# A change to a kernel

A Trainium2 kernel in raw Bass. Each change is traced through the code before it is run; then its result is given, and at the end why.

## The inputs

From the reference program:

~~~python
D_MODEL = 1024
BATCH = 1
SEQ = 512
DEPTH = 1
N_MEM = 256
EPS = 1e-6
GLA_HEADS = 4
GLA_DK = D_MODEL // (2 * GLA_HEADS)
GLA_DV = D_MODEL // GLA_HEADS
GLA_RANK = 16
GLA_GATE_NORM = 16.0
GLA_CHUNK = 64
DSA_HEADS = 8
DSA_KV_HEADS = 2
DSA_HD = D_MODEL // DSA_HEADS
IDX_HEADS = 8
IDX_DIM = 64
TOPK_MAX = 256
Q_BLOCK = 128
REL_BUCKETS = 32
REL_MAX_DIST = 128
X_HEADS = 4
X_HD = D_MODEL // X_HEADS
N_BRANCH = 3
SPLIT_SIZES = (
    GLA_HEADS * GLA_DK,
    GLA_HEADS * GLA_DK,
    GLA_HEADS * GLA_DV,
    GLA_RANK,
    GLA_HEADS * GLA_DV,
    DSA_HEADS * DSA_HD,
    DSA_KV_HEADS * DSA_HD,
    DSA_KV_HEADS * DSA_HD,
    IDX_HEADS * IDX_DIM,
    IDX_DIM,
    IDX_HEADS,
    DSA_HEADS * DSA_HD,
    X_HEADS * X_HD,
    X_HEADS * X_HD,
    N_BRANCH * D_MODEL,
)
W_IN_COLS = 11352
DEPTH_2 = 2
N_A_LAYERS = DEPTH_2 // 2
N_B_LAYERS = DEPTH_2 - N_A_LAYERS
HEAD_DIM = 64
ROPE_THETA = 10000.0
MLSTM_HEADS = 4
MLSTM_DQK = MLSTM_DV // 2
MLSTM_CHUNK = 64
def setup_inputs(seed=0):
    out = dict(first_inputs(seed))
    for name, value in second_inputs(seed + 1).items():
        if name != "x":
            out[name + "_2"] = value
    return out
def setup_inputs(seed=0):
    import zlib
    import numpy as np
    out = dict(_drawn_inputs(seed))
    spreads = {}
    factors = {'g_mem': 5.444,
     'g_mem_2': 3.64,
     'sinks_b_2': 27.334,
     'b_gla_a': 3.147,
     'g_gla': 2.872,
     'g_mlstm_out_2': 3.06,
     'g_kv_2': 8.0}
    for name, (base, spread) in spreads.items():
        noise = np.random.default_rng([zlib.crc32(name.encode()), seed]).standard_normal(out[name].shape)
        drawn = base * np.exp(spread * noise) if base else spread * noise
        out[name] = __import__('jax').numpy.asarray(drawn.astype(out[name].dtype))
    for name, factor in factors.items():
        out[name] = (out[name] * factor).astype(out[name].dtype)
    return out
~~~

## The kernel

This version passes the check below. Parts that the changes do not touch are left out, as marked.

~~~python
import math
from contextlib import ExitStack
import numpy as np
import concourse.bass as bass
from concourse import mybir
F32 = mybir.dt.float32
F32R = mybir.dt.float32r
I32 = mybir.dt.int32
U32 = mybir.dt.uint32
ALU = mybir.AluOpType
ACT = mybir.ActivationFunctionType
AX = mybir.AxisListType
P = 128
D = 1024
T = 512
NT = T // P
KT = D // P
C = 256
# ... lines 19 to 21 left out
GLA_H, GLA_DK, GLA_DV, GLA_RANK, GLA_NORM = 4, 128, 256, 16, 16.0
# ... lines 23 to 37 left out
O_XQ, O_XZ, O_GATES = 6232, 7256, 8280
K_ID, K_U64, K_U128, K_ONE, K_SWA, K_DCM, K_LCM, K_HOT, K_INV = (
    0, 128, 256, 384, 512, 768, 896, 1024, 1408)
K_ALL = 1440
V_PRE, V_MEM, V_GLA, V_MIX0, V_FFN0, V_KV, V_MIX1, V_FFN1, V_MEM0, V_MEM1 = (
    0, 8, 16, 18, 26, 34, 42, 50, 58, 66)
# ... lines 44 to 49 stand in the diff
PI_IN = 3.1415925
def swa_columns():
    order = []
    for block in range(SW_H // 2):
# ... lines 54 to 57 left out
def slots():
    out = []
    def full(w, col, r0=0, rt=KT, n=C):
        out.append([(w, r0, rt, col, n, 0)])
    def run(w, col, n, **k):
        for c in range(0, n, C):
            full(w, col + c, **k)
    out.append([("w_in", 0, KT, O_IK, 64, 0), ("w_in", 0, KT, O_IK, 64, 64),
                ("w_in", 0, KT, O_GA, 16, 128), ("w_in", 0, KT, O_IW, 8, 144)])
    run("w_in", O_IQ, 512)
    run("w_in", O_GQ, 512)
# ... lines 69 to 77 stand in the diff
    run("w_in", O_DZ, 1024)
    for c in range(4):
        full("w_in", O_GATES + D + C * c)
        full("w_dsa_out", C * c)
    run("w_mem_kv", 0, 2048)
    run("w_in", O_XQ, 1024)
# ... lines 84 to 113 left out
class Waits:
    def __init__(self, eng, chain):
        self.eng, self.chain, self.at, self.links = eng, chain, {}, 0
    def next(self, sem, by=1):
        self.at[sem.name] = self.at.get(sem.name, 0) + by
        self.eng.wait_ge(sem, self.at[sem.name])
    def link(self, instruction):
        self.links += 1
        instruction.then_inc(self.chain, 1)
        self.eng.wait_ge(self.chain, self.links)
def build(nc, stream, x_in, mem_in, mem2_in, consts, cols, gposts, wup, gmlb, pos_in, line, out):
    ctx = ExitStack()
    with ctx:
# ... lines 127 to 130 left out
            def place(tensor, at, shape, dt=F32):
                with ExitStack() as inner:
                    if at:
                        inner.enter_context(nc.sbuf_tensor(f"before_{tensor}", [P, int(at * 256)], F32))
                    return inner.enter_context(nc.sbuf_tensor(tensor, shape, dt))
# ... lines 136 to 141 left out
        K = sb("K", [P, K_ALL])
        V = sb("V", [P, V_COLS])
        gpost = sb("gpost", [P, D])
        small = sb("small", [P, 512])
        place, close = region("H", 32)
        hhi = place("hhi", 0, [P, KT, T], F32R)
        hlo = place("hlo", 16, [P, KT, T], F32R)
# ... lines 149 to 155 left out
        place, close = region("XR", 16)
# ... lines 157 to 161 left out
        place, close = region("R", 99)
        yhi = place("yhi", 0, [P, KT, T], F32R)
        ylo = place("ylo", 16, [P, KT, T], F32R)
        merged = place("merged", 32, [P, KT, T])
# ... lines 166 to 172 left out
        gsig = place("gsig", 52, [P, 2, T])
        gprod = place("gprod", 56, [P, 2, T])
        ikT = place("ikT", 96, [P, T])
        iq = place("iq", 32, [P, 4, T])
        relu = place("relu", 40, [P, 4, T])
        gq = place("gq", 48, [P, GLA_H, T])
        gk = place("gk", 56, [P, GLA_H, T])
        gv = place("gv", 64, [P, NT, D])
        go = place("go", 80, [P, KT, T])
        spT = place("spT", 80, [P, T])
        la = place("la", 0, [P, NT, 512])
        gkt = place("gkt", 8, [P, GLA_H, T])
        S_t = place("S_t", 0, [P, 4, GLA_H, GLA_DV])
        gktok = place("gktok", 16, [P, NT, 512])
        attm = place("attm", 24, [P, 2, GLA_H, P])
# ... lines 188 to 196 stand in the diff
        do = place("do", 80, [P, DSA_H, T])
        pt = place("pt", 0, [P, 2, 2, NT, P])
        lg = place("lg", 16, [P, 3, 2, T])
        xq = place("xq", 48, [P, 8, T])
        mk = place("mk", 64, [P, 8, M])
        mv = place("mv", 72, [P, 2, D])
# ... lines 203 to 219 left out
        at = place("at", 8, [P, NT, T])
# ... lines 221 to 246 left out
        PS = ctx.enter_context(nc.psum_tensor("PS", [P, 8, 512], F32))
# ... lines 248 to 250 left out
        ones = K[:, K_ONE:K_ONE + P]
# ... lines 252 to 257 left out
        epsv = V[:, V_EPS:V_EPS + 1]
        ss = small[:, 0:16]
        root = small[:, 16:32]
# ... lines 261 to 266 left out
        dec = small[:, 104:136].rearrange("p (h c) -> p h c", h=GLA_H)
        lgt = small[:, 136:168].rearrange("p (t g) -> p t g", t=NT)
        lex = small[:, 184:200].rearrange("p (t h) -> p t h", t=NT)
        lgf = small[:, 200:216].rearrange("p (t h) -> p t h", t=NT)
        bi = small[:, 216:280].rearrange("p (s j h) -> p s j h", s=4, j=4)
        rstd16 = small[:, 280:296]
        nsink = small[:, 296:308]
        esink = small[:, 352:360].rearrange("p (b t) -> p b t", b=2)
        part = small[:, 368:384].rearrange("p (t c) -> p t c", t=NT)
# ... lines 276 to 282 stand in the diff
            first = 2 * (m % 2)
            return [first, first + 1] + [b for b in range(KT) if b // 2 != m % 2]
        def logit_banks(u):
            return 2 * (u % 2) + (4 if u < 2 else 0)
        def score_bank(s):
            bank, at_ = ((4, 0), (5, 0), (6, 0), (5, 384))[s]
            return PS[:, bank, at_:at_ + T - s * P]
        S = {}
# ... lines 291 to 294 left out
        hi_ready = [sem(f"hi_ready{p}") for p in range(2)]
        lo_ready = [sem(f"lo_ready{p}") for p in range(2)]
        slot_used = [sem(f"slot_used{p}") for p in range(2)]
        pair_free = [sem(f"pair_free{p}") for p in range(2)]
# ... lines 299 to 305 stand in the diff
                x_new gt_turned gate_soft gate_abs gate_exp logf_ready cl_psum bi_ready lb_psum lb_ready
                lsc_psum lw_arg lw_exp at_ready num_psum hm_ready hm_root hm_done hm_turned rope_arg rope_sin
                rope_done rope_turned rot_copied ffn_a ffn_hi ffn_lo ffo_free ones_ready o_half pos_loaded x_again
# ... lines 309 to 312 left out
        def _(pe):
# ... lines 314 to 320 left out
            def slot_begin():
                pe.wait_ge(lo_ready[n % 2], n // 2 + 1)
                if m >= 2:
                    pe.wait_ge(pair_free[m % 2], m // 2)
            def gemm_features(hi, lo, groups=(0, P), tokens=T, arrival=None):
                nonlocal n, m
                slot_begin()
                p = n % 2
                for g, c in enumerate(groups):
                    for i, k in enumerate(row_order(m) if arrival is normed else range(KT)):
                        if arrival and g == 0:
                            arrival(i)
                        last = three(PS[:, 2 * (m % 2) + g, 0:tokens], i, KT,
                                     (whi[:, p, k, c:c + P], wlo[:, p, k, c:c + P]), (hi[:, k, :], lo[:, k, :]))
                last.then_inc(slot_used[p], 1)
                n, m = n + 1, m + 1
            def gemm_tokens(hi, lo, width=C, tiles=NT, arrival=None):
                nonlocal n, m
                slot_begin()
                p = n % 2
                for t in range(tiles):
                    out_ = PS[:, 2 * (m % 2) + t // 2, (t % 2) * C:(t % 2) * C + width]
                    for i, k in enumerate(row_order(m) if arrival is normed else range(KT)):
                        if arrival and t == 0:
                            arrival(i)
                        last = three(out_, i, KT, (hi[:, k, t * P:t * P + P], lo[:, k, t * P:t * P + P]),
                                     (whi[:, p, k, 0:width], wlo[:, p, k, 0:width]))
                last.then_inc(slot_used[p], 1)
                n, m = n + 1, m + 1
            def stored():
                for b in range(2):
                    pe.wait_ge(pair_free[b], (m + 1 - b) // 2)
            def all_but_last_stored():
                pe.wait_ge(pair_free[m % 2], m // 2)
# ... lines 355 to 423 left out
            def merge():
                for c in range(4):
                    gemm_features(hhi, hlo)
                    if c == 0:
                        w.next(S["y_lo"], 4)
                    gemm_features(yhi, ylo)
# ... lines 430 to 507 stand in the diff
                        vc = slice(h * GLA_DV + v * P, h * GLA_DV + v * P + P)
                        bank = 4 if h < 2 else 7
                        nc.tensor.matmul(PS[:, bank, i * P:i * P + P], gv[:, t, vc], attm[:, t % 2, h, :], start=True, stop=False)
                        if t:
                            nc.tensor.matmul(PS[:, bank, i * P:i * P + 64], S_t[:, (2 * t) % 4, h, v * P:v * P + P],
                                             gq[:, h, t * P:t * P + 64], start=False, stop=False)
# ... lines 514 to 533 stand in the diff
            def logits(u, b):
                qt, heads = u // 4, 2 * (u % 4)
                for i in range(2):
# ... lines 537 to 573 left out
            def feed_forward():
# ... lines 575 to 583 left out
                with pe.Fori(0, FFT // 2) as i:
                    for p, g, kk, mm in ((a, ga, ka, ma), (b, gb, kb, mb)):
                        pe.wait_ge(lo_ready[p], i + (kk + 1))
                        pe.wait_ge(pair_free[g], i + mm)
# ... lines 588 to 594 left out
                        last.then_inc(slot_used[p], 1)
                n, m = n + FFT, m + FFT
                for c in range(4):
# ... lines 598 to 601 left out
                    for r in range(0, FFT, KT):
# ... lines 603 to 612 left out
                        last.then_inc(slot_used[p], 1)
# ... lines 614 to 730 left out
        def _(act):
            w = Waits(act, S["act_chain"])
            n = m = 0
            def copy(out_, in_, scale=1.0, func=ACT.Copy):
                return nc.scalar.activation(out_, in_, func, scale=scale)
# ... lines 736 to 741 left out
            def pair():
                return PS[:, 2 * (m % 2):2 * (m % 2) + 2, :]
            def pair_tokens():
                return pair().rearrange("p b (u c) -> p (b u) c", u=2)
            def taken(instruction):
                nonlocal n, m
                instruction.then_inc(pair_free[m % 2], 1)
                split(n + 2)
                n, m = n + 1, m + 1
            def computed():
                act.wait_ge(slot_used[n % 2], n // 2 + 1)
            def store_features(dst, c, scale=1.0, tokens=T):
                computed()
                taken(copy(dst[:, 2 * c:2 * c + 2, :], pair()[:, :, 0:tokens], scale))
            def store_tokens(dst, c, scale=1.0, tiles=NT, func=ACT.Copy):
                computed()
                taken(copy(dst[:, :, c * C:(c + 1) * C], pair_tokens()[:, 0:tiles, :], scale, func))
            def passed(splits=True):
                nonlocal n, m
                if splits:
                    split(n + 2)
                n, m = n + 1, m + 1
            def row_roots(src, junk, tiles, out_, arrival, signal):
                for t in range(tiles):
                    arrival(t)
                    w.link(nc.scalar.activation(junk[:, t], src[:, t], ACT.Square, accum_out=ss[:, out_ + t:out_ + t + 1]))
                    nc.scalar.activation(root[:, out_ + t:out_ + t + 1], ss[:, out_ + t:out_ + t + 1], ACT.Sqrt, bias=epsv,
                                         scale=1.0 / D).then_inc(S[signal], 1)
# ... lines 770 to 802 left out
            def z_gate(c):
                computed()
                taken(copy(zbuf[:, 2 * c:2 * c + 2, :], pair(), func=ACT.Silu))
# ... lines 806 to 810 left out
            def output_upper(o, c):
                w.next(S["z_prod"])
                copy(yhi[:, 2 * c:2 * c + 2, :], o[:, 2 * c:2 * c + 2, :]).then_inc(S["y_hi"], 1)
            def merge(last=False):
                for c in range(4):
                    computed()
                    if c:
                        act.wait_ge(pair_free[(m + 1) % 2], (m + 1) // 2)
                    taken(copy(gsig[:, :, :], pair(), func=ACT.Sigmoid))
                    passed()
                    if last:
                        w.next(S["merged_ready"])
                        copy(dhi[:, 2 * c:2 * c + 2, :], merged[:, 2 * c:2 * c + 2, :]).then_inc(S["y_hi"], 1)
# ... lines 824 to 839 left out
            def memory_attention(heads, cross, dst, beside=None, slot=None):
                p_, pt_ = (xp, xpt) if cross else (xp2, xpt2)
                def exps(h):
                    for t in range(NT):
                        last = nc.scalar.activation(p_[:, h % 3, t, :],
                                                    PS[:, logit_banks(h) + t // 2, (t % 2) * C:(t % 2) * C + C], ACT.Exp,
                                                    bias=nmax[:, h % 2, t:t + 1], accum_out=psum_[:, h % 2, t:t + 1])
# ... lines 847 to 862 left out
            split(0)
            upper(V_PRE, hhi)
            split(1)
# ... lines 866 to 905 stand in the diff
                w.next(S["go_copied"])
# ... lines 907 to 919 stand in the diff
            def exps(u):
                L = (u // 4 + 1) * P
                for i in range(2):
                    last = nc.scalar.activation(lg[:, u % 3, i, 0:L], lg[:, u % 3, i, 0:L], ACT.Exp,
                                                bias=nmax[:, u % 2, i:i + 1], accum_out=psum_[:, u % 2, i:i + 1])
# ... lines 925 to 946 left out
            def feed_forward(gain):
# ... lines 948 to 955 left out
                with act.Fori(0, FFT // 2) as i:
                    act.wait_ge(slot_used[sg], i + (kg + 1))
                    copy(fs[:, :, :], PS[:, 2 * pg:2 * pg + 2, :], func=ACT.Silu).then_inc(pair_free[pg], 1)
# ... lines 959 to 962 left out
                    act.wait_ge(slot_used[su], i + (ku + 1))
# ... lines 964 to 968 left out
                for c in range(4):
                    for r in range(0, FFT, KT):
                        act.wait_ge(slot_used[n % 2], n // 2 + 1)
# ... lines 972 to 981 left out
            for c in range(4):
# ... lines 983 to 987 left out
                if c == 1:
# ... lines 989 to 993 left out
                    nc.scalar.activation(lex[:, :, :], lex[:, :, :], ACT.Ln, bias=1.0).then_inc(S["la_exp"], 1)
            w.next(S["lb_psum"])
            copy(Lb[:, :, :], PS[:, 4:8, :]).then_inc(S["lb_ready"], 1)
            for h in range(ML_H):
# ... lines 998 to 1000 left out
                for s in range(NT):
                    for j in range(s, NT):
                        js = slice(j * P, j * P + P)
                        src, bias = (at[:, s, js], 0.0) if j == s else (Lb[:, h, js], bi[:, s, j, h:h + 1])
# ... lines 1005 to 1069 left out
        def _(dve):
# ... lines 1071 to 1073 left out
            def split(s):
                if s < NS:
                    dve.wait_ge(hi_ready[s % 2], s // 2 + 1)
                    V_.tensor_tensor(wlo[:, s % 2], raw[:, s % 2], whi[:, s % 2], ALU.subtract).then_inc(lo_ready[s % 2], 1)
            def pair():
                return PS[:, 2 * (m % 2):2 * (m % 2) + 2, :]
            def passed(count=1):
                nonlocal n, m
                for _ in range(count):
                    split(n + 2)
                    n, m = n + 1, m + 1
            def stored():
                for b in range(2):
                    dve.wait_ge(pair_free[b], (m + 1 - b) // 2)
            def norm_rows(t, src, dst, at_, roots, signal):
                w.next(roots)
                w.link(V_.reciprocal(rstd[:, at_ + t:at_ + t + 1], root[:, at_ + t:at_ + t + 1]))
                V_.tensor_scalar(dst[:, t], src[:, t], rstd[:, at_ + t:at_ + t + 1], None, ALU.mult).then_inc(signal, 1)
# ... lines 1092 to 1094 left out
            def lower(gain, hi, lo, ks=None):
                for k in ks or row_order(m):
                    w.next(S["hhi_ready"])
                    V_.scalar_tensor_tensor(lo[:, k, :], PS[:, k, 0:hi.shape[2]], V[:, gain + k:gain + k + 1],
                                            hi[:, k, :], ALU.mult, ALU.subtract).then_inc(S["hlo_ready"], 1)
            def take_output(o, c, banks, free):
                dve.wait_ge(slot_used[n % 2], n // 2 + 1)
                def take(tiles):
                    return V_.tensor_tensor(o[:, tiles, c * C:(c + 1) * C], banks[:, tiles],
                                            gpost[:, c * C:(c + 1) * C].unsqueeze(1).broadcast_to([P, 2, C]), ALU.mult)
                take(slice(0, 2)).then_inc(S["o_half"], 1)
                w.next(S["o_sq"], 2)
                if c == 3:
                    V_.tensor_reduce(ss[:, 0:NT], part[:, :, :], AX.X, ALU.add).then_inc(S["o_sum"], 1)
                take(slice(2, 4)).then_inc(free, 1)
# ... lines 1110 to 1118 left out
            def residual(o, more=True):
                w.next(S["o_root"])
                w.link(V_.reciprocal(rstd[:, 0:NT], root[:, 0:NT]))
                for t in range(NT):
                    V_.scalar_tensor_tensor(X[:, t], o[:, t], rstd[:, t:t + 1], X[:, t], ALU.mult, ALU.add).then_inc(S["x_new"], 1)
# ... lines 1124 to 1127 left out
            def output_part(src, c, hi, lo_):
                w.next(S["y_hi"])
                V_.tensor_tensor(lo_, src[:, 2 * c:2 * c + 2, :], hi, ALU.subtract).then_inc(S["y_lo"], 1)
            def output_lower(o, c):
                output_part(o, c, yhi[:, 2 * c:2 * c + 2, :], ylo[:, 2 * c:2 * c + 2, :])
            def z_products(o):
                for c in range(4):
                    oc = o[:, 2 * c:2 * c + 2, :]
                    dve.wait_ge(pair_free[m % 2], m // 2 + 1)
                    V_.tensor_tensor(oc, oc, ztmp[:, :, :], ALU.mult).then_inc(S["z_prod"], 1)
                    passed()
                    output_lower(o, c)
            def merge(branch):
                nonlocal n, m
                for c in range(4):
                    mc = merged[:, 2 * c:2 * c + 2, :]
# ... lines 1144 to 1167 stand in the diff
                    sums, r = psum_[:, u % 2, 0:count], prec[:, u % 2, 0:count]
                    if sink:
                        w.link(V_.tensor_tensor(r, sums, esink[:, u % 2, :], ALU.add))
                        sums = r
                    w.link(V_.reciprocal(r, sums))
                    V_.tensor_tensor(p(u), p(u), r.unsqueeze(2).broadcast_to([P, count, p(u).shape[2]]), ALU.mult)\
# ... lines 1174 to 1192 left out
            def index_sum(qt, half):
                score = seen(qt)
                for h in range(4 * half, 4 * half + 4):
                    w.next(S["relu_ready"])
                    r_, iw = relu[:, h % 4, 0:(qt + 1) * P], iwt[:, qt, h:h + 1]
                    if h == 0:
                        last = V_.tensor_scalar(score, r_, iw, None, ALU.mult)
                    else:
                        last = V_.scalar_tensor_tensor(score, r_, iw, score, ALU.mult, ALU.add)
                    last.then_inc(S["relu_used"], 1)
                    w.next(S["relu_used"])
            def take(qt, rounds, first=False, last=False):
                if first:
                    w.next(S["score_masked"])
                for r in range(rounds):
                    w.link(V_.max(top8, seen(qt)))
                    w.link(V_.match_replace(seen(qt), top8, seen(qt), TAKEN))
                if last:
                    w.link(V_.tensor_scalar(seen(qt), seen(qt), TAKEN, NEG, ALU.not_equal, ALU.mult))
            for t in range(NT):
                norm_rows(t, X, xn, 4, S["norm_root"], S["xn_ready"])
# ... lines 1214 to 1225 stand in the diff
            for c in range(2):
# ... lines 1227 to 1295 stand in the diff
                qt, heads = u // 4, 2 * (u % 4)
                L = (qt + 1) * P
                near = min(L, C)
                l_ = lg[:, u % 3, :, 0:L]
                mask = seen(qt) if qt else dcm
                w.link(V_.tensor_tensor(l_, PS[:, logit_banks(u):logit_banks(u) + 2, 0:L], mask.unsqueeze(1).broadcast_to([P, 2, L]), ALU.add))
# ... lines 1302 to 1315 left out
            def feed_forward(gain, loads, more=True):
# ... lines 1317 to 1323 left out
                with dve.Fori(0, FFT // 2) as i:
                    dve.wait_ge(hi_ready[sg], i + (kg + 2))
                    V_.tensor_tensor(wlo[:, sg], raw[:, sg], whi[:, sg], ALU.subtract).then_inc(lo_ready[sg], 1)
                    dve.wait_ge(pair_free[pg], i + (mg + 1))
                    dve.wait_ge(slot_used[su], i + (ku + 1))
                    V_.tensor_tensor(fa[:, :, :], PS[:, 2 * pu:2 * pu + 2, :], fs[:, :, :], ALU.mult).then_inc(pair_free[pu], 1)
                    dve.wait_ge(pair_free[pu], i + ((m + 1) // 2 + 1))
                    V_.tensor_copy(small[:, 336:337], fa[:, 0, 0:1]).then_inc(S["ffn_a"], 1)
# ... lines 1332 to 1335 left out
                    V_.tensor_tensor(wlo[:, su], raw[:, su], whi[:, su], ALU.subtract).then_inc(lo_ready[su], 1)
# ... lines 1337 to 1356 left out
            V_.tensor_tensor(lgt, PS[:, 4, 0:32].rearrange("p (t g) -> p t g", t=NT),
                             V[:, V_BG:V_BG + 8].unsqueeze(1).broadcast_to([P, NT, 8]), ALU.add).then_inc(S["gate_soft"], 1)
            w.next(S["gate_abs"])
            V_.tensor_scalar(lgt, lgt, SOFTCAP, None, ALU.mult).then_inc(S["gate_exp"], 1)
            w.next(S["la_exp"])
            V_.scalar_tensor_tensor(lgf, lgt[:, :, 4:8], 0.0, lex, ALU.min, ALU.subtract).then_inc(S["logf_ready"], 1)
# ... lines 1363 to 1408 left out
            for k in range(6):
                w.next(S["y_hi"])
                V_.tensor_tensor(yalo[:, k, :], PS[:, 4 + k % 4, :], yahi[:, k, :], ALU.subtract).then_inc(S["y_lo"], 1)
# ... lines 1412 to 1435 left out
            def rotate(src, dst):
# ... lines 1437 to 1446 left out
                V_.tensor_tensor(y[:, :, :, 1, :], xc[:, :, :, 1, :], xs[:, :, :, 1, :], ALU.add).then_inc(S["rope_done"], 1)
# ... lines 1448 to 1471 left out
        def _(pool):
            w = Waits(pool, S["pool_chain"])
            def gain(i):
# ... lines 1475 to 1480 stand in the diff
                           linet[:, :].unsqueeze(1).broadcast_to([DSA_H, P, 384])).then_inc(S["line_stored"], 16)
            pool.wait_ge(S["line_stored"], 16)
            pool.dma_start(tbias[:, :, :], bass.AP(line.tensor, P - 1, [[LINE, P], [LINE_HEAD, DSA_H], [1, C]]))\
# ... lines 1484 to 1494 left out
            pool.dma_start(gmb[:, :], gmlb.broadcast_to([P, 768])).then_inc(S["gml_loaded"], 16)
# ... lines 1496 to 1501 left out
        def _(sp):
            for t in range(NT):
                sp.dma_start(X[:, t, :], x_in[t * P:t * P + P, :]).then_inc(S[f"x_loaded{t}"], 16)
                if t == 0:
                    sp.dma_start(V[:, :], cols).then_inc(S["vectors_loaded"], 16)
                    sp.dma_start(K[:, 0:P], consts[:, 0:P]).then_inc(S["ident_loaded"], 16)
# ... lines 1508 to 1515 stand in the diff
                    sp.wait_ge(lo_ready[p], i)
                    sp.dma_start(raw[:, p], stream[bass.ds(i, 1), p]).then_inc(raw_ready[p], 16)
            if NS % 2:
                sp.wait_ge(lo_ready[0], NS // 2)
                sp.dma_start(raw[:, 0], stream[NS // 2, 0]).then_inc(raw_ready[0], 16)
            for t in range(NT):
                sp.wait_ge(S["x_new"], NT * 4 + t + 1)
                sp.dma_start(out[t * P:t * P + P, :], X[:, t, :]).then_inc(S["out_stored"], 16)
            sp.wait_ge(S["out_stored"], 16 * NT)
# ... lines 1525 to 1557 left out
        for name, row, tiles, column, width, place in pieces:
# ... lines 1559 to 1561 left out
    for at, v in ((V_PRE, a["g_pre"][0]), (V_MEM, a["g_mem"][0]), (V_GLA, a["g_gla"][0]),
                  (V_MIX0, a["g_mix_pre_2"][0]), (V_FFN0, a["g_ffn_pre_2"][0]), (V_KV, a["g_kv_2"]),
                  (V_MIX1, a["g_mix_pre_2"][1]), (V_FFN1, a["g_ffn_pre_2"][1]),
                  (V_MEM0, a["g_mem_2"][0]), (V_MEM1, a["g_mem_2"][1])):
# ... lines 1566 to 1590 left out
~~~

## The check

Each version is built for the chip and then run in the instruction-level simulator with its race detector on. The run must end, and the outputs must be finite and agree with the reference within bounds. A version can fail by a data race, a semaphore race, a deadlock, NaN or inf, wrong values, a read of memory that it has not written, or a refusal by the build. The simulator fills memory that was never written with NaN and refuses most reads of bytes that still belong to an earlier tile.

## Change 1, to the kernel above

~~~diff
--- before.py
+++ after.py
@@ -44,6 +44,7 @@
 V_EPS, V_BG, V_SINK = 74, 82, 90
 V_ALL = 102
 V_COLS = V_ALL + DSA_H
+BIAS_ROW = 32
 LINE = 512
 LINE_HEAD = (LINE + 1) * P
 TURN = (6.28125, 0.0019350051879882812, 3.0199159795074593e-07)
@@ -69,9 +70,8 @@
     run("w_in", O_GK, 512)
     run("w_in", O_GV, 1024)
     run("w_in", O_GZ, 1024)
-    for c in range(4):
-        full("w_in", O_GATES + C * c)
-        full("w_gla_out", C * c)
+    run("w_in", O_GATES, D)
+    run("w_gla_out", 0, D)
     run("w_in", O_DK, 256)
     run("w_in", O_DQ, 1024)
     run("w_in", O_DV, 256)
@@ -188,9 +188,9 @@
         lscr = place("lscr", 16, [P, NT, 512])
         zbuf = place("zbuf", 32, [P, KT, T])
         gsq = place("gsq", 28, [P, KT, P])
-        ge = place("ge", 26, [P, 3, T])
-        wup_s = place("wup_s", 26, [GLA_RANK, 512])
-        ba_s = place("ba_s", 28, [1, 512])
+        ge = place("ge", 24, [P, 2, 2, T])
+        wup_s = place("wup_s", 26, [BIAS_ROW + 1, 512])
+        gsig4 = place("gsig4", 48, [P, 4, 2, T])
         dq = place("dq", 48, [P, DSA_H, T])
         dk = place("dk", 64, [P, DSA_KV, T])
         dv = place("dv", 68, [P, NT, C])
@@ -276,7 +276,6 @@
         posf = small[:, 312:316]
         posi = small[:, 316:320].bitcast(I32)
         lden = small[:, 320:324]
-        blast = small[:, 324:332]
         def seen(qt):
             return maskt[:, sum(MASK_COLS[:qt - 1]):sum(MASK_COLS[:qt])]
         def row_order(m):
@@ -299,7 +298,7 @@
         for name in """x_loaded0 x_loaded1 x_loaded2 x_loaded3 vectors_loaded ident_loaded tables_loaded gate_w_loaded
                 gpost_loaded gml_loaded out_stored norm_root xn_ready mem_root memn_ready norm_turned hhi_ready
                 hlo_ready act_chain dve_chain pool_chain z_gain z_prod y_hi y_lo merged_ready special_ready
-                iw_turned la_psum la_exp la_ready b_psum eb_ready ediff_ready ekt_ready gk_ready kt_turned
+                iw_turned la_psum la_exp la_ready b_psum eb_ready gk_ready kt_turned rows_set ssq_copied
                 kt_copied att_psum att_ready gla_upd S_ready go_psum go_copied sq_ready ssq_psum gla_root
                 gla_rstd rs_psum mem_loaded line_ready line_stored tbias_loaded idx_psum relu_ready relu_used
                 score_masked lg_psum lg_ready p_exp p_norm p_turned pt_ready pv_psum o_copied o_sq o_sum o_root
@@ -430,78 +429,79 @@
             pe.wait_ge(S["ident_loaded"], 16)
             turn_normed(xn, S["xn_ready"])
             gemm_features(hhi, hlo, arrival=normed)
-            for c in range(2):
-                gemm_features(hhi, hlo)
+            gemm_features(hhi, hlo)
             pe.wait_ge(S["tables_loaded"], 16)
+            pe.wait_ge(pair_free[0], 1)
             for t in range(NT):
                 nc.tensor.transpose(PS[:, 4, t * 32:t * 32 + 32], spT[0:32, t * P:t * P + P], ident[0:32, 0:32])
             nc.tensor.matmul(PS[0:DSA_H, 5, 0:384], relb_v, hot, start=True, stop=True).then_inc(S["iw_turned"], 1)
+            gemm_features(hhi, hlo)
+            pe.wait_ge(S["gate_w_loaded"], 32)
+            pe.wait_ge(S["rows_set"], 2)
+            w.next(S["special_ready"])
+            w.next(S["line_ready"])
+            for t in range(NT):
+                last = nc.tensor.matmul(PS[:, 4 + t, :], spT[0:BIAS_ROW + 1, t * P:t * P + P], wup_s[:, :], start=True, stop=True)
+            last.then_inc(S["la_psum"], 1)
             for c in range(4):
                 gemm_features(hhi, hlo)
                 if c == 0:
-                    stored()
-                    w.next(S["special_ready"])
-                    w.next(S["line_ready"])
+                    w.next(S["la_ready"])
+                    all_but_last_stored()
                 index_scores(1 + c // 2, c % 2)
-            for c in range(4):
+            for c in range(3):
                 gemm_tokens(hhi, hlo)
                 if c < 2:
                     index_scores(3, c)
             w.next(S["relu_ready"], 4)
-            stored()
-            pe.wait_ge(S["gate_w_loaded"], 32)
-            for t in range(NT):
-                nc.tensor.matmul(PS[:, 4 + t, :], spT[0:GLA_RANK, t * P:t * P + P], wup_s[:, :], start=True, stop=False)
-                last = nc.tensor.matmul(PS[:, 4 + t, :], ones[0:1, :], ba_s[:, :], start=False, stop=True)
-            last.then_inc(S["la_psum"], 1)
-            gemm_features(hhi, hlo)
-            w.next(S["la_ready"])
             for h in range(GLA_H):
                 for t in range(NT):
                     last = nc.tensor.matmul(PS[:, 4 + h, t * P:t * P + P], la[:, t, h * P:h * P + P], u64, start=True, stop=True)
                 last.then_inc(S["b_psum"], 1)
-            for c in range(2):
-                gemm_features(hhi, hlo)
+            gemm_tokens(hhi, hlo)
             for h in range(GLA_H):
                 w.next(S["gk_ready"])
                 for t in range(NT):
                     last = nc.tensor.transpose(PS[:, 4 + h, t * P:t * P + P], gkt[:, h, t * P:t * P + P], ident)
                 last.then_inc(S["kt_turned"], 1)
+            gemm_features(hhi, hlo)
             w.next(S["kt_copied"], GLA_H)
             def gla_products(t):
                 tk = slice(t * P, t * P + P)
                 for h in range(GLA_H):
-                    last = nc.tensor.matmul(PS[:, 2, h * P:h * P + P], gk[:, h, tk], gq[:, h, tk], start=True, stop=True)
+                    last = nc.tensor.matmul(PS[:, 7, h * P:h * P + P], gk[:, h, tk], gq[:, h, tk], start=True, stop=True)
                 last.then_inc(S["att_psum"], 1)
-            def gla_update(c):
-                if c == 2 * NT - 1:
-                    return
-                if c >= 2:
-                    pe.wait_ge(S["S_ready"], c - 1)
+            def gla_update(c, h, bank):
                 t, r = c // 2, slice(64 * (c % 2), 64 * (c % 2) + 64)
-                for h in range(GLA_H):
-                    last = nc.tensor.matmul(PS[:, (0 if c % 2 else 5) + h // 2, (h % 2) * C:(h % 2) * C + GLA_DV],
-                                            gktok[r, t, h * P:h * P + P], gv[r, t, h * GLA_DV:(h + 1) * GLA_DV],
-                                            start=True, stop=True)
-                last.then_inc(S["gla_upd"], 1)
+                return nc.tensor.matmul(PS[:, bank + h // 2, (h % 2) * C:(h % 2) * C + GLA_DV],
+                                        gktok[r, t, h * P:h * P + P], gv[r, t, h * GLA_DV:(h + 1) * GLA_DV],
+                                        start=True, stop=True)
             def gla_square_sums(t):
                 w.next(S["sq_ready"])
                 for h in range(GLA_H):
                     for v in range(2):
-                        last = nc.tensor.matmul(PS[:, 3, 4 * t + h:4 * t + h + 1], gsq[:, 2 * h + v, :],
+                        last = nc.tensor.matmul(PS[:, 4, h:h + 1], gsq[:, 2 * h + v, :],
                                                 ones[:, 0:1], start=(v == 0), stop=(v == 1))
                 last.then_inc(S["ssq_psum"], 1)
-            gla_products(0)
-            gla_update(0)
-            gla_update(1)
-            for t in range(NT):
+            def gla_tile(t):
+                nonlocal m
+                if t:
+                    w.next(S["go_copied"])
+                gla_products(t)
+                if t:
+                    gla_square_sums(t - 1)
+                if t + 1 < NT:
+                    pe.wait_ge(pair_free[m % 2], m // 2)
+                    pe.wait_ge(S["S_ready"], 2 * t + 1)
+                    for h in range(GLA_H):
+                        gla_update(2 * t + 1, h, 2 * (m % 2))
+                        last = gla_update(2 * t + 2, h, 5)
+                    last.then_inc(S["gla_upd"], 1)
+                    m = m + 1
                 w.next(S["att_ready"])
-                if t + 1 < NT:
-                    gla_products(t + 1)
-                    gla_update(2 * t + 2)
                 pe.wait_ge(S["S_ready"], 2 * t + 1)
                 if t:
-                    w.next(S["go_copied"])
+                    w.next(S["ssq_copied"])
                 for h in range(GLA_H):
                     for v in range(2):
                         i = (h % 2) * 2 + v
@@ -514,20 +514,29 @@
                         last = nc.tensor.matmul(PS[:, bank, i * P + 64:i * P + P], S_t[:, (2 * t + 1) % 4, h, v * P:v * P + P],
                                                 gq[:, h, t * P + 64:t * P + P], start=False, stop=True)
                 last.then_inc(S["go_psum"], 1)
-                if t + 1 < NT:
-                    gla_update(2 * t + 3)
-                if t:
-                    gla_square_sums(t - 1)
+            for h in range(GLA_H):
+                last = gla_update(0, h, 5)
+            last.then_inc(S["gla_upd"], 1)
+            for t in range(NT):
+                gemm_features(hhi, hlo)
+                gla_tile(t)
+            gemm_features(hhi, hlo)
+            w.next(S["go_copied"])
             gla_square_sums(NT - 1)
-            w.next(S["go_copied"])
             gemm_features(hhi, hlo)
             w.next(S["gla_rstd"])
+            w.next(S["ssq_copied"])
             for h in range(GLA_H):
                 for t in range(NT):
                     last = nc.tensor.matmul(PS[:, 4 + h, t * P:t * P + P],
                                             rstd16[:, 4 * t + h:4 * t + h + 1].broadcast_to([P, P]), ident, start=True, stop=True)
             last.then_inc(S["rs_psum"], 1)
-            merge()
+            gemm_features(hhi, hlo)
+            def gla_part(i):
+                if i % 2 == 0:
+                    w.next(S["y_lo"])
+            for c in range(4):
+                gemm_features(yhi, ylo, arrival=None if c else gla_part)
             for c in range(5):
                 gemm_features(hhi, hlo)
             all_but_last_stored()
@@ -866,40 +875,40 @@
             computed()
             copy(ikT[:, :], PS[:, 0, :])
             taken(copy(spT[0:32, :], PS[0:32, 1, :]))
-            for c in range(2):
-                store_features(iq, c)
+            store_features(iq, 0)
             w.next(S["iw_turned"])
             copy(linet[:, :], PS[0:DSA_H, 5, 0:384]).then_inc(S["line_ready"], 1)
+            store_features(iq, 1)
+            w.next(S["la_psum"])
+            w.link(copy(lscr[:, :, :], PS[:, 4:8, :], func=ACT.Abs))
+            w.link(copy(lscr[:, :, :], lscr[:, :, :], -1.0, ACT.Exp))
+            nc.scalar.activation(lscr[:, :, :], lscr[:, :, :], ACT.Ln, bias=1.0).then_inc(S["la_exp"], 1)
             for c in range(2):
                 store_features(gq, c, GLA_DK ** -0.5)
                 index_relu(1, c)
             for c in range(2):
                 store_features(gk, c)
                 index_relu(2, c)
-            for c in range(4):
+            for c in range(3):
                 store_tokens(gv, c)
                 if c < 2:
                     index_relu(3, c)
-            w.next(S["la_psum"])
-            w.link(copy(lscr[:, :, :], PS[:, 4:8, :], func=ACT.Abs))
-            w.link(copy(lscr[:, :, :], lscr[:, :, :], -1.0, ACT.Exp))
-            nc.scalar.activation(lscr[:, :, :], lscr[:, :, :], ACT.Ln, bias=1.0).then_inc(S["la_exp"], 1)
-            z_gate(0)
             for h in range(GLA_H):
                 w.next(S["b_psum"])
-                if h:
+                if h >= 2:
                     w.next(S["gk_ready"])
-                copy(ge[:, 0, :], PS[:, 4 + h, :], 1.0 / GLA_NORM, ACT.Exp)
-                copy(ge[:, 1, :], PS[:, 4 + h, :], -1.0 / GLA_NORM, ACT.Exp).then_inc(S["eb_ready"], 1)
-                w.next(S["ediff_ready"])
-                copy(ge[:, 2, :], ge[:, 2, :], 1.0 / GLA_NORM, ACT.Exp).then_inc(S["ekt_ready"], 1)
-            z_gate(1)
-            z_gate(2)
+                copy(ge[:, h % 2, 0, :], PS[:, 4 + h, :], 1.0 / GLA_NORM, ACT.Exp)
+                copy(ge[:, h % 2, 1, :], PS[:, 4 + h, :], -1.0 / GLA_NORM, ACT.Exp).then_inc(S["eb_ready"], 1)
+            store_tokens(gv, 3)
             for h in range(GLA_H):
                 w.next(S["kt_turned"])
                 copy(gktok[:, :, h * P:h * P + P], PS[:, 4 + h, :].rearrange("p (t d) -> p t d", t=NT))\
                     .then_inc(S["kt_copied"], 1)
-            for t in range(NT):
+            z_gate(0)
+            def gla_tile(t):
+                nonlocal m
+                if t + 1 < NT:
+                    m = m + 1
                 w.next(S["go_psum"])
                 copy(go[:, 0:4, t * P:t * P + P], PS[:, 4, :].rearrange("p (v t) -> p v t", v=4))
                 copy(go[:, 4:8, t * P:t * P + P], PS[:, 7, :].rearrange("p (v t) -> p v t", v=4)).then_inc(S["go_copied"], 1)
@@ -907,13 +916,25 @@
                 if t:
                     w.next(S["ssq_psum"])
                 copy(gsq[:, :, :], go[:, :, t * P:t * P + P], func=ACT.Square).then_inc(S["sq_ready"], 1)
-            w.next(S["ssq_psum"])
-            nc.scalar.activation(root[:, 0:16], PS[:, 3, 0:16], ACT.Sqrt, bias=epsv, scale=1.0 / GLA_DV)\
+            def branch_gate(c):
+                computed()
+                taken(copy(gsig4[:, c], pair(), func=ACT.Sigmoid))
+            for t in range(NT - 1):
+                z_gate(t + 1)
+                gla_tile(t)
+            gla_tile(NT - 1)
+            branch_gate(0)
+            branch_gate(1)
+            w.next(S["ssq_copied"], NT)
+            nc.scalar.activation(root[:, 0:16], ss[:, 0:16], ACT.Sqrt, bias=epsv, scale=1.0 / GLA_DV)\
                 .then_inc(S["gla_root"], 1)
-            z_gate(3)
+            branch_gate(2)
             for c in range(4):
                 output_upper(go, c)
-            merge()
+            branch_gate(3)
+            for c in range(4):
+                computed()
+                passed()
             store_features(dk, 0)
             for c in range(4):
                 store_features(dq, c, DSA_HD ** -0.5)
@@ -1144,24 +1165,18 @@
                     dve.wait_ge(pair_free[m % 2], m // 2 + 1)
                     passed()
                     dve.wait_ge(slot_used[n % 2], n // 2 + 1)
-                    if branch == 0:
-                        last = V_.tensor_tensor(mc, pair(), gsig[:, :, :], ALU.mult)
-                        last.then_inc(pair_free[m % 2], 1)
+                    V_.tensor_tensor(gprod[:, :, :], pair(), gsig[:, :, :], ALU.mult).then_inc(pair_free[m % 2], 1)
+                    dve.wait_ge(pair_free[m % 2], m // 2 + 1)
+                    last = V_.tensor_tensor(mc, mc, gprod[:, :, :], ALU.add)
+                    if branch == 2:
+                        last.then_inc(S["merged_ready"], 1)
                     else:
-                        V_.tensor_tensor(gprod[:, :, :], pair(), gsig[:, :, :], ALU.mult).then_inc(pair_free[m % 2], 1)
-                        dve.wait_ge(pair_free[m % 2], m // 2 + 1)
-                        last = V_.tensor_tensor(mc, mc, gprod[:, :, :], ALU.add)
-                        if branch == 2:
-                            last.then_inc(S["merged_ready"], 1)
-                        else:
-                            w.link(last)
+                        w.link(last)
                     passed()
                     if branch == 2:
                         w.next(S["y_hi"])
                         V_.tensor_tensor(dlo[:, 2 * c:2 * c + 2, :], mc, dhi[:, 2 * c:2 * c + 2, :], ALU.subtract)\
                             .then_inc(S["y_lo"], 1)
-                    if not branch:
-                        take(3, 4, last=(c == 3))
             def attention(units, p, count, peaks, sink=False, beside=None, slot=0):
                 def scale(u):
                     w.next(S["p_exp"])
@@ -1214,12 +1229,16 @@
             split(0)
             lower(V_PRE, hhi, hlo)
             split(1)
-            passed(3)
+            passed(2)
             w.next(S["iw_turned"])
             V_.tensor_scalar(iwt, PS[:, 4, 0:128].rearrange("p (t c) -> p t c", t=NT)[:, :, 16:24],
                              IDX_H ** -0.5, IDX_D ** -0.5, ALU.mult, ALU.mult).then_inc(S["special_ready"], 1)
             w.next(S["special_ready"])
             V_.tensor_scalar(nsink, V[:, V_SINK:V_SINK + SW_H], -1.0, None, ALU.mult)
+            passed()
+            w.next(S["la_exp"])
+            V_.scalar_tensor_tensor(la[:, :, :], PS[:, 4:8, :], 0.0, lscr[:, :, :], ALU.min, ALU.subtract)\
+                .then_inc(S["la_ready"], 1)
             for c in range(2):
                 passed()
                 index_sum(1, c)
@@ -1227,69 +1246,87 @@
                 passed()
                 index_sum(2, c)
                 take(1, 4, first=(c == 0))
-            for c in range(4):
+            for c in range(2):
                 passed()
-                if c < 2:
-                    index_sum(3, c)
-                    take(1, 4, last=(c == 1))
-                else:
-                    take(2, 4, first=(c == 2))
-            w.next(S["la_exp"])
-            V_.scalar_tensor_tensor(la[:, :, :], PS[:, 4:8, :], 0.0, lscr[:, :, :], ALU.min, ALU.subtract)\
-                .then_inc(S["la_ready"], 1)
+                index_sum(3, c)
+                take(1, 4, last=(c == 1))
             passed()
             for h in range(GLA_H):
                 w.next(S["eb_ready"])
-                b_ = PS[:, 4 + h, :].rearrange("p (c t) -> p c t", t=64)
-                w.link(V_.tensor_copy(blast, b_[:, :, 63]))
-                V_.tensor_tensor(ge[:, 2, :].rearrange("p (c t) -> p c t", t=64), blast.unsqueeze(2).broadcast_to([P, 8, 64]), b_,
-                                 ALU.subtract).then_inc(S["ediff_ready"], 1)
-                V_.tensor_copy(dec[:, h, :], ge[:, 0, :].rearrange("p (c t) -> p c t", t=64)[:, :, 63])
-                V_.tensor_tensor(gq[:, h, :], gq[:, h, :], ge[:, 0, :], ALU.mult)
-                w.next(S["ekt_ready"])
-                w.link(V_.tensor_tensor(gkt[:, h, :], gk[:, h, :], ge[:, 2, :], ALU.mult))
-                V_.tensor_tensor(gk[:, h, :], gk[:, h, :], ge[:, 1, :], ALU.mult).then_inc(S["gk_ready"], 1)
-            passed(2)
-            w.next(S["kt_copied"], GLA_H)
+                up, down = ge[:, h % 2, 0, :], ge[:, h % 2, 1, :]
+                V_.tensor_copy(dec[:, h, :], up.rearrange("p (c t) -> p c t", t=64)[:, :, 63])
+                w.link(V_.tensor_tensor(gk[:, h, :], gk[:, h, :], down, ALU.mult))
+                V_.tensor_tensor(gkt[:, h, :].rearrange("p (c t) -> p c t", t=64), gk[:, h, :].rearrange("p (c t) -> p c t", t=64),
+                                 dec[:, h, :].unsqueeze(2).broadcast_to([P, 8, 64]), ALU.mult)
+                V_.tensor_tensor(gq[:, h, :], gq[:, h, :], up, ALU.mult).then_inc(S["gk_ready"], 1)
+            passed()
+            w.next(S["gk_ready"], GLA_H)
             w.link(V_.memset(attm[:, :, :, :], 0.0))
+            take(2, 4, first=True)
+            passed()
+            def gla_state(c, bank, free=None):
+                for h in range(GLA_H):
+                    new, upd = S_t[:, (c + 1) % 4, h, :], PS[:, bank + h // 2, (h % 2) * C:(h % 2) * C + C]
+                    if c:
+                        last = V_.scalar_tensor_tensor(new, S_t[:, c % 4, h, :], dec[:, h, c:c + 1], upd, ALU.mult, ALU.add)
+                    else:
+                        last = V_.tensor_copy(new, upd)
+                    if free is not None and h == 0:
+                        last.then_inc(free, 1)
+                last.then_inc(S["S_ready"], 1)
+                w.next(S["S_ready"])
+            def square_sums(t):
+                w.next(S["ssq_psum"])
+                V_.tensor_copy(ss[:, 4 * t:4 * t + 4], PS[:, 4, 0:4]).then_inc(S["ssq_copied"], 1)
+            w.next(S["gla_upd"])
+            gla_state(0, 5)
+            take(2, 4)
             for t in range(NT):
                 w.next(S["att_psum"])
                 V_.copy_predicated(attm[:, t % 2], u64.bitcast(U32).unsqueeze(1).broadcast_to([P, GLA_H, P]),
-                                   PS[:, 2, :].rearrange("p (h t) -> p h t", h=GLA_H)).then_inc(S["att_ready"], 1)
-                for c in (2 * t, 2 * t + 1):
-                    if c == 2 * NT - 1:
-                        break
+                                   PS[:, 7, :].rearrange("p (h t) -> p h t", h=GLA_H)).then_inc(S["att_ready"], 1)
+                if t:
+                    square_sums(t - 1)
+                if t + 1 < NT:
                     w.next(S["gla_upd"])
-                    for h in range(GLA_H):
-                        new, upd = S_t[:, (c + 1) % 4, h, :], PS[:, (0 if c % 2 else 5) + h // 2, (h % 2) * C:(h % 2) * C + C]
-                        if c:
-                            last = V_.scalar_tensor_tensor(new, S_t[:, c % 4, h, :], dec[:, h, c:c + 1], upd, ALU.mult, ALU.add)
-                        else:
-                            last = V_.tensor_copy(new, upd)
-                    last.then_inc(S["S_ready"], 1)
-                    w.next(S["S_ready"])
-            w.next(S["gla_root"])
-            V_.reciprocal(rstd16, root[:, 0:16]).then_inc(S["gla_rstd"], 1)
+                    odd = (m + 1) % 2
+                    gla_state(2 * t + 1, 2 * odd)
+                    gla_state(2 * t + 2, 5, free=pair_free[odd])
+                    m = m + 1
+                passed()
+                if t < 2:
+                    take(2, 4, last=(t == 1))
             def z_gain(c):
                 for v in range(2):
                     V_.scalar_tensor_tensor(go[:, 2 * c + v, :], go[:, 2 * c + v, :], V[:, V_GLA + v:V_GLA + v + 1],
                                             zbuf[:, 2 * c + v, :], ALU.mult, ALU.mult).then_inc(S["z_gain"], 1)
-            stored()
-            for c in range(3):
+            w.next(S["sq_ready"], NT)
+            for c in range(2):
                 z_gain(c)
-            take(2, 8, last=True)
+            square_sums(NT - 1)
+            w.next(S["gla_root"])
+            V_.reciprocal(rstd16, root[:, 0:16]).then_inc(S["gla_rstd"], 1)
             passed()
-            stored()
-            z_gain(3)
+            for c in range(2, 4):
+                z_gain(c)
+            passed()
             w.next(S["rs_psum"])
             for h in range(GLA_H):
                 w.next(S["z_gain"], 2)
                 gh = go[:, 2 * h:2 * h + 2, :]
                 V_.tensor_tensor(gh, gh, PS[:, 4 + h, :].unsqueeze(1).broadcast_to([P, 2, T]), ALU.mult).then_inc(S["z_prod"], 1)
+                if h:
+                    output_lower(go, h - 1)
+            output_lower(go, GLA_H - 1)
+            passed()
+            take(3, 0, first=True)
             for c in range(4):
-                output_lower(go, c)
-            take(3, 0, first=True)
-            merge(0)
+                gate = m - 4
+                dve.wait_ge(pair_free[gate % 2], gate // 2 + 1)
+                dve.wait_ge(slot_used[n % 2], n // 2 + 1)
+                V_.tensor_tensor(merged[:, 2 * c:2 * c + 2, :], pair(), gsig4[:, c], ALU.mult).then_inc(pair_free[m % 2], 1)
+                passed()
+                take(3, 4, last=(c == 3))
             passed(5)
             dve.wait_ge(S["tbias_loaded"], 16)
             def peaks(u):
@@ -1475,6 +1512,9 @@
                 if i:
                     pool.wait_ge(S["x_new"], NT * i)
                 pool.dma_start(gpost[:, :], gposts[i:i + 1, :].broadcast_to([P, D])).then_inc(S["gpost_loaded"], 16)
+            pool.memset(wup_s[:, :], 0.0).then_inc(S["rows_set"], 1)
+            w.next(S["rows_set"])
+            pool.memset(spT[BIAS_ROW:BIAS_ROW + 1, :], 1.0).then_inc(S["rows_set"], 1)
             gain(0)
             w.next(S["line_ready"])
             pool.dma_start(bass.AP(line.tensor, 0, [[LINE_HEAD, DSA_H], [LINE + 1, P], [1, 384]]),
@@ -1508,8 +1548,9 @@
             for p in range(2):
                 sp.dma_start(raw[:, p], stream[0, p]).then_inc(raw_ready[p], 16)
             sp.dma_start(K[:, P:K_ALL], consts[:, P:K_ALL]).then_inc(S["tables_loaded"], 16)
-            sp.dma_start(wup_s[:, :], wup[0:GLA_RANK, :]).then_inc(S["gate_w_loaded"], 16)
-            sp.dma_start(ba_s[:, :], wup[GLA_RANK:GLA_RANK + 1, :]).then_inc(S["gate_w_loaded"], 16)
+            sp.wait_ge(S["rows_set"], 1)
+            sp.dma_start(wup_s[0:GLA_RANK, :], wup[0:GLA_RANK, :]).then_inc(S["gate_w_loaded"], 16)
+            sp.dma_start(wup_s[BIAS_ROW:BIAS_ROW + 1, :], wup[GLA_RANK:GLA_RANK + 1, :]).then_inc(S["gate_w_loaded"], 16)
             sp.dma_start(posi, pos_in).then_inc(S["pos_loaded"], 16)
             with sp.Fori(1, NS // 2) as i:
                 for p in range(2):
~~~

### Trace

1. Inventory, in diff order.
- `BIAS_ROW = 32`. `slots()` now streams four gate slots, then four `w_gla_out` slots.
- Region R: `ge` 24..32 KiB, `wup_s` 26..28 with 33 rows, `gsig4` 48..64. `ba_s` and `blast` go.
- Semaphores: `rows_set` and `ssq_copied` in, `ediff_ready` and `ekt_ready` out.
- PE: gate matmul moved early with K=33, banks 4..7. Products go to bank 7, odd updates to a gemm pair, even updates to 5/6, square sums to bank 4. GLA tiles interleave with gemms.
- ACT: softplus early, two exps per head, `branch_gate` into `gsig4`.
- DVE: `gkt` from `dec`, `gla_state`, `square_sums`, a new branch-0 merge, redistributed `take`.
- Pool: two memsets. SP: gate DMAs wait on `rows_set`.

2. Slot count. PE: special, 2 iq, 2 gq, 2 gk, 4 gv (n=0..10), z0 n=11, then z1, z2, z3, g0 in the tile loop (12..15), g1, g2, g3 (16..18), outputs 19..22. ACT: `z_gate(0)`, three in the loop, four `branch_gate`, four `passed`: 23. DVE: 2+1+2+2+2+1+1+1 = 12, four in the loop, then 3 and 4: 23. The stream order z, gates, gla_out matches.

3. Do the three copies of `m` agree? PE: z1 m=12, tile 0 takes m=13, z2 14, tile 1 15, z3 16, tile 2 17, g0 18, g1 19, g2 20, g3 21, outputs 22..25. ACT adds one after each `z_gate(t + 1)`, so branch 0 is at 18. DVE enters t=0 with m=12, `odd` = 1, leaves at 14; t=1 and t=2 also give `odd` = 1; t=3 leaves 19, then three `passed` reach 22. All end at 26.

4. `pair_free[1]`: six increments through z0. PE tile 0 waits m//2 = 6, tile 1 waits 7, tile 2 waits 8, g1 waits 9; DVE supplies 7, 8, 9 on the first read of `gla_state(2t+2)`, after the odd state has waited on `S_ready`. Each new increment follows a PE write that waited for the one before, so no wait has two possible sources. In the merge, `gate = m - 4` gives 18: `pair_free[0]` >= 10; 19: [1] >= 10; 20: [0] >= 11; 21: [1] >= 11. DVE's own increment at m=22 comes only after PE waited for 11, so it cannot stand in for branch 2.

5. Early gate matmul. Bank 4 is read by DVE for `iwt` (`special_ready`), bank 5 by ACT for `linet` (`line_ready`); PE waits for both. The transposes of `spT` follow `pe.wait_ge(pair_free[0], 1)`, which the `spT` copy raises. Rows 16..31 of `wup_s` are zero by the memset, and SP waits for it before its DMAs; `gate_w_loaded` 32 covers both. Row 32 of `spT` is written by Pool, `rows_set` 2. K=33 starts at partition 0 on both operands, the memset on partition 32. Rows 24..31 of `spT` are written by the same ACT copy as rows 0..23. Legal.

6. What else lives at R 80..82 KiB on partition 32 when Pool's memset runs at the start? `spT` formerly received bytes only after the first gemm. If `xn` or a start-up buffer lies there, nothing orders the memset against it. The placements of `xn` and `linet` are left out; this stays open.

7. la reuse. ACT reads banks 4..7 (Abs, linked), DVE reads them after `la_exp`, PE waits `la_ready` before `index_scores`. `all_but_last_stored()` at m=4 waits `pair_free[0]` >= 2, iq1; iq0 was waited for at m=3. `relu_ready` precedes `b_psum`. Closed.

8. Head loop. `ge` slot h%2 is rewritten at h=2 after `gk_ready` >= 1. `wup_s` under `ge` was consumed before `la_psum`. DVE: `dec` copied, `gk` linked, then `gkt = gk * dec`, that is k·exp(-b)·exp(blast), the old exp(blast-b) in another order; exp(-b) was already formed before. PE transposes into bank 4+h after `gk_ready`, which implies ACT's two reads. DVE no longer reads those banks.

9. GLA tile banks, t=0: `kt_copied` 4 frees banks 4..7. Update 0 writes 5/6; products write 7; PE waits S_ready >= 1 before update 2 into 5/6. `att_ready` frees bank 7 before outputs of heads 2 and 3. t=1: `go_copied` 1, products, square sums in bank 4, S_ready >= 3, `ssq_copied` 1 before bank 4 is rewritten. t=3: no update, S_ready >= 7, and states 0..6 give 7. The last square sums wait `go_copied` 4, and rs waits `ssq_copied` 4. The clearing by `start=True` drops flags, not data (PSUM page of the Trainium skill), so earlier columns of bank 4 survive.

10. `S_t` slots: tile t makes states 2t+2 and 2t+3 over those tile t-1 read; DVE waits `gla_upd`, issued by PE after those outputs. Matmuls complete in program order on PE, as the TensorE page of the Trainium skill states. Slots 2 and 3 cover `gkt`, already transposed; slot 1 covers `la`, already used.

11. Overlays. `attm` 24..28 over `ge` slot 0: memset after `gk_ready` 4. `gsq` 28..32 follows `go_psum`. `gsig4` over gq/gk: `branch_gate(0)` follows ACT's wait for `go_psum` 4. `zbuf` over iq/relu follows their last readers through `gk_ready`. `dq` at 48: its gemm m=27 waits `pair_free[1]` >= 13, the last merge read. `merged` over `zbuf`: DVE has waited on `z_gain`. `ylo` 16..32 comes after rs, hence after `gsq` and `gktok` reads.

12. Cycle hunt. PE g2 needs only branch 0. `gla_rstd` needs `gla_root`, which needs branch 1 and `ssq_copied` 4; that needs `sq_ready` 4 and PE's final sums, issued after g1. None waits on rs. DVE `output_lower(h-1)` needs `y_hi`, from ACT after `branch_gate(2)`, and g2 precedes rs. `gla_part` waits y_lo 1..4 at i = 0, 2, 4, 6 with order `range(KT)`, matching chunk 2c. Split(20) needs `branch_gate(3)` after `output_upper`; only output 1 uses it. No cycle.

13. `take` rounds: qt=1 has 16; qt=2 has 4+4+4+4 = 16 as before; qt=3 has 0+16. `score_masked` is awaited three times, in order. `z_gain` waits `sq_ready` 4 before altering `go`.

14. Later code sees m larger by 3, so the pair parity flips. Printed users compute from m (`row_order`, `pair`, `(m + 1) // 2 + 1`). `logit_banks(u)` is fixed: u<2 uses banks 4..7 and later units 0..3; the waits before those later units are left out. If one relied on parity, a race would follow; it cannot be shown from the print.

15. Weighing. No printed line gives a fault; every count closes. The riskiest new access in print is the odd update written into the gemm pair, closed by `pe.wait_ge(pair_free[m % 2], m // 2)` together with `free=pair_free[odd]`. The residue is the early memset of `spT` and the flipped parity, both of which would be races. The forecast is a pass.

Verdict before the run: it passes the check (chance of passing: 72 in 100).

### Result

The version passed the check. It also gave the right result on a Trainium2 chip.

## Why change 1 passed

A near version failed with a data race:

~~~text
RaceCondition: Serialization hazard (Pool instruction with Q7 core 2 writing SBUF partitions 32-47 then Pool instruction with Q7 core 0 writing SBUF partitions 32-47): the earlier instruction is Pool instruction #5 and engine Pool is only synchronized with Pool instructions through #4 when the current instruction issues; two Q7 cores both reading, or both writing, the same 16 SBUF partitions at the same time can corrupt data and hang the Pool engine (seen on trn2 hardware). Make the Pool engine wait for the earlier instruction's completion before it issues the current one.
Earlier instruction:
[cut]
~~~

From that version to this one:

~~~diff
--- before.py
+++ after.py
@@ -1514,4 +1514,5 @@
                 pool.dma_start(gpost[:, :], gposts[i:i + 1, :].broadcast_to([P, D])).then_inc(S["gpost_loaded"], 16)
             pool.memset(wup_s[:, :], 0.0).then_inc(S["rows_set"], 1)
+            w.next(S["rows_set"])
             pool.memset(spT[BIAS_ROW:BIAS_ROW + 1, :], 1.0).then_inc(S["rows_set"], 1)
             gain(0)
~~~

The easiest place to break is the pair of Pool memsets. `pool.memset(wup_s[:, :], 0.0)` covers `[BIAS_ROW + 1, 512]`, 33 partitions from 0, so its Q7 core 2 writes partition 32. `pool.memset(spT[BIAS_ROW:BIAS_ROW + 1, :], 1.0)` starts at partition 32; cores are counted from the operand's start, so core 0 writes there. The two write different tiles, yet two cores reach the same 16-partition group.

`w.next(S["rows_set"])` between them makes Pool wait for `rows_set` at 1, the first memset's completion increment. The near version lacked only that line. Its message names core 2, then core 0, both writing partitions 32-47, with #5 as the earlier instruction and Pool synchronized only through #4 when the later one issued. That fits these two memsets.

The deciding rule comes from the message: such an overlap can corrupt data and hang Pool, so Pool must wait for the earlier completion. The GPSIMD page supports the premise: consecutive Pool instructions are no barrier between cores.

The other large risk, odd updates written into a gemm pair, is held by `pe.wait_ge(pair_free[m % 2], m // 2)`: tiles 0, 1 and 2 wait for 6, 7 and 8, and `free=pair_free[odd]` supplies 7, 8 and 9.

The trace in hindsight. The forecast was right. Steps 3 and 4 decided it: `m` agrees on PE, ACT and DVE, ending at 26, and every `pair_free` threshold recounts correctly. The trace has a gap: step 5 checks the start partitions, the zero fill and the SP wait, but never asks whether two neighbouring Pool memsets overlap across Q7 cores, nor cites the wait between them. Step 15 therefore names another access as the riskiest. Steps 6 and 14 left doubts resting on omitted lines, an early tenant under `spT` and the flipped parity; the simulator's race detector reported neither in the passing run.

To carry over. When a change puts two Pool compute instructions next to each other, map each operand's partitions to Q7 cores from its own start partition, and require a completion wait or an explicit drain if different cores both read, or both write, one 16-partition group, even where the tiles differ.
